# A change to a kernel

A Trainium2 kernel in raw Bass. Each change is traced through the code before it is run; then its result is given, and at the end why.

## The inputs

From the reference program:

~~~python
D_MODEL = 1024
BATCH = 1
SEQ = 256
DEPTH = 2
MEM_LEN = 256
EPS = 1e-6
SB_HEADS = 8
SB_HEAD_DIM = 64
SB_WIDTH = SB_HEADS * SB_HEAD_DIM
SB_BLOCK = 128
GLA_HEADS = 4
GLA_DK = 64
GLA_DV = 128
GLA_KW = GLA_HEADS * GLA_DK
GLA_VW = GLA_HEADS * GLA_DV
GLA_GATE_RANK = 16
GLA_GATE_TAU = 16.0
GLA_CHUNK = 64
CA_HEADS = 4
CA_HEAD_DIM = 128
CA_WIDTH = CA_HEADS * CA_HEAD_DIM
N_BRANCH = 3
IN_SPLITS = (SB_WIDTH, SB_WIDTH, SB_WIDTH, GLA_KW, GLA_KW, GLA_VW, GLA_GATE_RANK, GLA_VW, CA_WIDTH, N_BRANCH * D_MODEL)
IN_WIDTH = 3 * SB_WIDTH + 2 * GLA_KW + 2 * GLA_VW + GLA_GATE_RANK + CA_WIDTH + N_BRANCH * D_MODEL
D_FF = 2816
N_EXPERTS = 8
TOP_K = 2
D_FF_EXPERT = 3584
N_DENSE = (DEPTH + 1) // 2
N_MOE = DEPTH // 2
kernel_name = 'hybrid_sb_gla_memxattn_moe_trunk'
_drawn_inputs = setup_inputs
def setup_inputs(seed: int = 0) -> dict:
    key = jax.random.key(seed)
    ks = jax.random.split(key, 24)
    f32 = jnp.float32
    L = DEPTH
    def nrm(k, shape, fan_in):
        return jax.random.normal(k, shape, f32) * (fan_in ** -0.5)
    def gain(k, shape):
        return 1.0 + 0.1 * jax.random.normal(k, shape, f32)
    return {
        'x': jax.random.normal(ks[0], (BATCH, SEQ, D_MODEL), f32),
        'mem': jax.random.normal(ks[1], (BATCH, MEM_LEN, D_MODEL), f32),
        'mix_norm_g': gain(ks[2], (L, D_MODEL)),
        'w_in': nrm(ks[3], (L, D_MODEL, IN_WIDTH), D_MODEL),
        'sb_q_g': gain(ks[4], (L, SB_HEAD_DIM)),
        'sb_k_g': gain(ks[5], (L, SB_HEAD_DIM)),
        'gla_a_up': nrm(ks[6], (L, GLA_GATE_RANK, GLA_KW), GLA_GATE_RANK),
        'gla_a_b': 0.1 * jax.random.normal(ks[7], (L, GLA_KW), f32),
        'gla_o_g': gain(ks[8], (L, GLA_DV)),
        'ca_q_g': gain(ks[9], (L, CA_HEAD_DIM)),
        'ca_k_g': gain(ks[10], (L, CA_HEAD_DIM)),
        'mem_norm_g': gain(ks[11], (L, D_MODEL)),
        'w_mem_kv': nrm(ks[12], (L, D_MODEL, 2 * CA_WIDTH), D_MODEL),
        'w_br_sb': nrm(ks[13], (L, SB_WIDTH, D_MODEL), SB_WIDTH),
        'w_br_gla': nrm(ks[14], (L, GLA_VW, D_MODEL), GLA_VW),
        'w_br_ca': nrm(ks[15], (L, CA_WIDTH, D_MODEL), CA_WIDTH),
        'w_out': nrm(ks[16], (L, D_MODEL, D_MODEL), D_MODEL),
        'ffn_norm_g': gain(ks[17], (L, D_MODEL)),
        'ff_w_gate_up': nrm(ks[18], (N_DENSE, D_MODEL, 2 * D_FF), D_MODEL),
        'ff_w_down': nrm(ks[19], (N_DENSE, D_FF, D_MODEL), D_FF),
        'moe_w_router': nrm(ks[20], (N_MOE, D_MODEL, N_EXPERTS), D_MODEL),
        'moe_w_gate_up': nrm(ks[21], (N_MOE, N_EXPERTS, D_MODEL, 2 * D_FF_EXPERT), D_MODEL),
        'moe_w_down': nrm(ks[22], (N_MOE, N_EXPERTS, D_FF_EXPERT, D_MODEL), D_FF_EXPERT),
    }
def setup_inputs(seed=0):
    import zlib
    import numpy as np
    out = dict(_drawn_inputs(seed))
    spreads = {}
    factors = {'ca_q_g': 2.844}
    for name, (base, spread) in spreads.items():
        noise = np.random.default_rng([zlib.crc32(name.encode()), seed]).standard_normal(out[name].shape)
        drawn = base * np.exp(spread * noise) if base else spread * noise
        out[name] = __import__('jax').numpy.asarray(drawn.astype(out[name].dtype))
    for name, factor in factors.items():
        out[name] = (out[name] * factor).astype(out[name].dtype)
    return out
~~~

## The kernel

This version passes the check below. Parts that the changes do not touch are left out, as marked.

~~~python
from contextlib import ExitStack
import concourse.bass as bass
from concourse import mybir
F32 = mybir.dt.float32
F32R = mybir.dt.float32r
I32 = mybir.dt.int32
U32 = mybir.dt.uint32
ALU = mybir.AluOpType
ACT = mybir.ActivationFunctionType
AX = mybir.AxisListType
P = 128
SEQ, DM, MEM = 256, 1024, 256
NT = SEQ // P
KT = DM // P
# ... lines 15 to 21 left out
D_FF, EXPERTS, D_EXP = 2816, 8, 3584
# ... lines 23 to 34 left out
STEPS = D_EXP // BW
HT = BW // P
GU = KT * BW // SLAB
EXP_SLABS = STEPS * (2 * GU + HT)
CAP = P
OVER = 3
SLOTS = EXPERTS + OVER
# ... lines 42 to 54 left out
def product_table(w_in, w_mem_kv, w_br, w_out, ff_gu, ff_down, w_router):
# ... lines 56 to 60 left out
        p.before = [q for q in table if q.banks & banks][-3:]
# ... lines 62 to 77 left out
    def rows(name, layer, w, r, n, lhs, banks):
        slabs = [w[r + P * k:r + P * (k + 1), :] for k in range(n)]
        add(name, layer, "rows", lhs, slabs, DM, banks, "rows")
    for l in range(LAYERS):
# ... lines 82 to 87 left out
        for b in range(BRANCHES):
            for h in range(2):
                cols(f"gate{h}", l, w_in[l], C_GATE + b * DM + h * BW, BW, "xt1", "act")
# ... lines 91 to 102 left out
def trunk(nc, x_in, mem_in, mix_norm_g, w_in, sb_q_g, sb_k_g, gla_a_up, gla_a_b, gla_o_g, ca_q_g,
# ... lines 104 to 111 left out
    result = out[0].rearrange("(t p) d -> p t d", p=P)
    with ExitStack() as ctx:
# ... lines 114 to 120 left out
        xs = sb("xs", [P, NT, DM])
        hn = sb("hn", [P, NT, DM])
        gain = sb("gain", [P, DM])
        gates = sb("gates", [P, NT, DM])
# ... lines 125 to 150 left out
        xt0 = sb("xt0", [P, 2, KT, SEQ], F32R)
# ... lines 152 to 176 left out
        th = xt0[:, :, :, :].rearrange("p s k t -> p (s k t)").rearrange(
            "p (s t d) -> p s t d", s=2, t=NT)
        xg = r1[:, 0:2048].rearrange("p (s k c) -> p s k c", s=2, k=KT)
# ... lines 180 to 208 left out
        ps = ctx.enter_context(nc.psum_tensor("ps", [P, 4 * BW], F32))
        raw_ready = [sem(f"raw_ready{i}") for i in range(RAW)]
        hi_ready, lo_ready, slab_used = sem("hi_ready"), sem("lo_ready"), sem("slab_used")
# ... lines 212 to 235 left out
        r_const, r_hi, r_lo, r_logit, r_assign, r_wd, r_table = (sem(f"route_{n}") for n in (
            "consts", "tokens_hi", "tokens_lo", "logits", "assigned", "weights", "table"))
        sel_ready, gathered, xg_hi, xg_lo, selt_turned, selt_ready = (sem(n) for n in (
            "sel_ready", "gathered", "xg_hi", "xg_lo", "selt_turned", "selt_ready"))
        y_cleared = sem("y_cleared")
        e_silu, e_h, e_turned, e_hi, e_lo, y_hi, y_lo, scattered, added = (sem(n) for n in (
            "e_silu", "e_h", "e_turned", "e_hi", "e_lo", "y_hi", "y_lo", "scattered", "added"))
        stored = sem("stored")
# ... lines 244 to 326 left out
                    take(0)
                take(1)
                edge("end")
        def after_norm(p):
            return p is first_gate or p.name == "router"
        def nth_of(name, l):
            return [p.nth for p in table if p.name == name and p.layer == l][0]
        def acts_before(p):
            return sum(q.taker == "act" for q in table[:table.index(p)])
        def residual(name, l, t):
            q = [q for q in table if q.name == name and q.layer == l][-1]
            return NT * (q.nth - 1) + t + 1
        def head_number(p):
            return [q for q in table if q.name in NORMED].index(p) + 1
        def head_dim(p):
            return SB_DH if p.name in ("sb_q", "sb_k") else CA_DH
        def hidden_tile(p):
            c = [q for q in table if q.name == "ff_up"].index(p)
            part = [x for x in FF_PARTS if FF_BLOCKS[c] in x][0]
            return (FF_BLOCKS[c][0] - part[0][0]) // P
        @block.sync
        def _(sp):
            for t in range(NT):
                sp.dma_start(hn[:, t, :], memory_in[:, t, :]).then_inc(first_tile[t], 16)
            for s, src in enumerate(flat):
                if s == AHEAD - 1:
                    sp.dma_start(xs[:, :, :], tokens).then_inc(x_loaded, 16)
                if s >= RAW:
                    sp.wait_ge(lo_ready, s - RAW + 1)
                dst = raw_slot(s)[:, 0:sizes[s]]
                if len(src.shape) == 3:
                    dst = dst.rearrange("p (k n) -> p k n", k=src.shape[1])
                sp.dma_start(dst, src).then_inc(raw_ready[s % RAW], 16)
            def expert_slabs(e, i):
                gate_up = moe_gate_up[0].rearrange("e (k p) n -> e p k n", p=P)
                j = 0
                def load(src, k):
                    nonlocal j
                    dst, ready, _ = exp_slots[j % EXP_RAW]
                    sp.wait_ge(lo_ready, i * EXP_SLABS + (PRE + j - EXP_RAW + 1))
                    if j == GATES_SLOT:
                        sp.wait_ge(norm_done, NT * (3 * LAYERS))
                    if k > 1:
                        dst = dst.rearrange("p (k n) -> p k n", k=k)
                    sp.dma_start(dst, src).then_inc(ready, 16)
                    j += 1
                def cols(c):
                    n = SLAB // BW
                    for k in range(0, KT, n):
                        load(gate_up[bass.ds(e, 1), :, k:k + n, c:c + BW]
                             .rearrange("e p k n -> p (e k) n"), n)
                def rows(s):
                    for k in range(HT * s, HT * (s + 1)):
                        load(moe_down[0][bass.ds(e, 1), P * k:P * (k + 1), :]
                             .rearrange("e p n -> p (e n)"), 1)
                for s in range(STEPS):
                    cols(BW * s)
                    cols(D_EXP + BW * s)
                    if s > 0:
                        rows(s - 1)
                rows(STEPS - 1)
            sp.wait_ge(merge_step, NT * BRANCHES * LAYERS)
            with sp.Fori(0, EXPERTS) as e:
                expert_slabs(e, e)
            sp.wait_ge(r_table, 1)
            slots = sp.value_load(slot_i[0:1, 0:1], min_val=EXPERTS, max_val=SLOTS)
            with sp.If(slots > EXPERTS) as _:
                with sp.Fori(EXPERTS, slots) as i:
# ... lines 395 to 403 stand in the diff
            def link(ins):
                nonlocal steps
                steps += 1
                ins.then_inc(pool_step, 1)
                pool.wait_ge(pool_step, steps)
            gain_order = [g[l] for l in range(LAYERS) for g in (mem_norm_g, mix_norm_g, ffn_norm_g)]
            def load_gain(k):
                if k > 0:
                    pool.wait_ge(norm_done, NT * k)
                pool.dma_start(gain[:, :], gain_order[k].rearrange("(o d) -> o d", o=1)
                               .broadcast_to([P, DM])).then_inc(gain_loaded, 16)
            def start():
                load_gain(0)
                link(pool.memset(half[:, :], -0.5))
                link(pool.memset(ident[:, :], 0.0))
                pool.affine_select(out=ident[:, :], in_=ident[:, :], compare_op=ALU.not_equal,
                                   fill=1.0, base=0, pattern=[[-1, P]], channel_multiplier=1)\
                    .then_inc(consts, 1)
                pool.wait_ge(consts, 1)
                inverse_root()
                load_gain(1)
            def mixer_constants():
                link(pool.memset(a_up[:, :, :], 0.0))
                for l in range(LAYERS):
                    for i, (g, n) in enumerate(((sb_q_g, SB_DH), (sb_k_g, SB_DH), (gla_o_g, GLA_DV),
                                                (ca_q_g, CA_DH), (ca_k_g, CA_DH))):
                        for r in range(0, P, n):
                            pool.dma_start(head_gains[r:r + n, l, i:i + 1],
                                           g[l].rearrange("(d o) -> d o", o=1),
                                           allow_slow_non_contiguous=True).then_inc(gains_loaded, 16)
                    pool.dma_start(a_up[0:GATE_RANK, l, :], gla_a_up[l]).then_inc(gains_loaded, 16)
                    pool.dma_start(a_up[BIAS:BIAS + 1, l, :], gla_a_b[l]
                                   .rearrange("(o d) -> o d", o=1)).then_inc(gains_loaded, 16)
                link(pool.memset(gaT[:, :], 0.0))
                link(pool.memset(gaT[BIAS:BIAS + 1, :], 1.0))
                link(pool.memset(neg_tri[:, :], -1.0))
                link(pool.memset(neg_one[:, :], -1.0))
                link(pool.memset(cum_tri[:, :], 1.0 / GATE_TAU))
                link(pool.memset(rev_tri[:, :], 1.0 / GATE_TAU))
                link(pool.affine_select(out=neg_tri[:, :], in_=neg_tri[:, :], compare_op=ALU.is_ge,
                                        fill=0.0, base=0, pattern=[[-1, P]], channel_multiplier=1))
                link(pool.affine_select(out=cum_tri[:, :], in_=cum_tri[:, :], compare_op=ALU.is_ge,
                                        fill=0.0, base=0, pattern=[[1, P]], channel_multiplier=-1))
                link(pool.affine_select(out=rev_tri[:, :], in_=rev_tri[:, :], compare_op=ALU.is_gt,
                                        fill=0.0, base=0, pattern=[[-1, P]], channel_multiplier=1))
                link(pool.memset(cum_tri[0:GLA_CHUNK, GLA_CHUNK:P], 0.0))
                pool.memset(rev_tri[GLA_CHUNK:P, 0:GLA_CHUNK], 0.0).then_inc(consts, 1)
                pool.wait_ge(consts, 2)
            norms = 0
            def inverse_root():
                nonlocal norms
                for t in range(NT):
                    norms += 1
                    pool.wait_ge(norm_ms, norms)
                    pool.tensor_tensor(nrstd[:, t:t + 1], nms[:, t:t + 1], half[:, 0:1], ALU.pow)\
                        .then_inc(norm_rs, 1)
                    pool.wait_ge(norm_rs, norms)
            def memory(l):
                inverse_root()
                load_gain(3 * l + 1)
                yield
                yield
            def x_norm(l):
                inverse_root()
                if l == 0:
                    mixer_constants()
                load_gain(3 * l + 2)
# ... lines 471 to 473 left out
            def ffn_norm(l):
                inverse_root()
                if l + 1 < LAYERS:
                    load_gain(3 * l + 3)
                    pool.wait_ge(turn_ready, NT * TURNS * (l + 1))
                    pool.dma_start(hn[:, :, :], memory_in).then_inc(mem_reloaded, 16)
# ... lines 480 to 568 left out
        def _(act):
# ... lines 570 to 598 left out
            def turned(dst, banks, t):
# ... lines 600 to 602 left out
                act.activation(dst[:, 0, :, t * P:(t + 1) * P],
                               banks[:, t * DM:(t + 1) * DM].rearrange("p (k t) -> p k t", k=KT),
                               ACT.Copy).then_inc(turn_hi, 1)
            def start():
                for t in range(NT):
                    act.wait_ge(first_tile[t], 16)
                    square(hn, t)
# ... lines 610 to 612 left out
            def memory(l):
                act.wait_ge(mem_reloaded, 16)
                for t in range(NT):
                    square(hn, t)
# ... lines 617 to 620 left out
            def x_norm(l):
                if l == 0:
                    act.wait_ge(x_loaded, 16)
                for t in range(NT):
                    if l > 0:
                        act.wait_ge(taken["rows"], residual("ff_down", l - 1, t))
                    square(xs, t)
# ... lines 628 to 634 left out
            def edge(p, at):
# ... lines 636 to 639 left out
                elif p.name == "out" and at in ("tile0", "end"):
                    t = int(at == "end")
                    act.wait_ge(taken["rows"], residual("out", p.layer, t))
                    square(xs, t)
# ... lines 644 to 648 left out
            def product(p, side, finish):
# ... lines 650 to 663 left out
                dst, func = {"mem_v": (cv, ACT.Copy), "sb_v": (sv, ACT.Copy),
# ... lines 665 to 667 left out
                             "gate1": (gates[:, :, BW:DM], ACT.Sigmoid),
# ... lines 669 to 798 left out
            for t in range(NT):
                act.activation(th[:, 0, t, :], hn[:, t, :], ACT.Copy).then_inc(r_hi, 1)
            act.wait_ge(r_assign, 1)
            act.activation(wd, wd, ACT.Exp).then_inc(r_wd, 1)
            act.wait_ge(gathered, 1)
            act.activation(xg[:, 0, :, :].rearrange("p k c -> p (k c)"), ps[:, DM:2 * DM], ACT.Copy)\
                .then_inc(xg_hi, 1)
            act.preload_act_table_set("silu_and_others")
            act.wait_ge(r_table, 1)
            slots = act.value_load(slot_i[0:1, 0:1], min_val=EXPERTS, max_val=SLOTS)
            with act.Fori(0, slots) as i:
# ... lines 810 to 825 left out
                act.activation(ysp[:, 0, :], ps[:, 0:DM], ACT.Copy).then_inc(y_hi, 1)
                used = 0
                for s in range(STEPS + 1):
                    if s < STEPS:
# ... lines 830 to 833 left out
                        if s > 0:
                            act.wait_ge(e_h, i * STEPS + s)
# ... lines 836 to 840 left out
                    else:
                        act.wait_ge(e_turned, i * STEPS + s)
                        act.activation(hts[buf[s - 1]][:, 0, :, :].rearrange("p k c -> p (k c)"),
                                       pa[:, 3 * BW:4 * BW], ACT.Copy).then_inc(e_hi, 1)
                    if s < STEPS:
# ... lines 846 to 848 left out
                    if s == STEPS - 1:
                        act.wait_ge(gathered, i * 2 + 3)
                        act.activation(xg[:, 0, :, :].rearrange("p k c -> p (k c)"),
                                       ps[:, DM:2 * DM], ACT.Copy).then_inc(xg_hi, 1)
# ... lines 853 to 856 left out
            act.wait_ge(slab_used, slots * EXP_SLABS + PRE)
            act.activation(ysp[:, 0, :], ps[:, 0:DM], ACT.Copy).then_inc(y_hi, 1)
        @block.vector
        def _(dve):
# ... lines 861 to 867 left out
            def splits_until(n):
                nonlocal done
                while done < min(n, PRE):
                    s, w = done, sizes[done]
                    dve.wait_ge(hi_ready, s + 1)
                    dve.tensor_tensor(w_lo[:, s % SPLIT, 0:w], raw_slot(s)[:, 0:w],
                                      w_hi[:, s % SPLIT, 0:w].bitcast(F32), ALU.subtract)\
# ... lines 875 to 882 left out
            def mean_square(t):
                dve.wait_ge(norm_sq, norms + t + 1)
                dve.tensor_scalar(nms[:, t:t + 1], nms[:, t:t + 1], 1.0 / DM, EPS, ALU.mult,
                                  ALU.add).then_inc(norm_ms, 1)
            def normalise(src, t):
# ... lines 888 to 890 left out
                dve.scalar_tensor_tensor(out=hn[:, t, :], in0=src[:, t, :], scalar=nrstd[:, t:t + 1],
# ... lines 892 to 896 left out
            def turned(dst, banks, t):
# ... lines 898 to 900 left out
                dve.tensor_tensor(
                    dst[:, 1, :, t * P:(t + 1) * P],
                    banks[:, t * DM:(t + 1) * DM].rearrange("p (k t) -> p k t", k=KT),
                    dst[:, 0, :, t * P:(t + 1) * P].bitcast(F32), ALU.subtract)\
# ... lines 905 to 908 left out
            def start():
                for t in range(NT):
                    dve.wait_ge(first_tile[t], 16)
                    mean_square(t)
                    normalise(hn, t)
# ... lines 914 to 916 left out
            def memory(l):
# ... lines 918 to 920 left out
                for t in range(NT):
                    normalise(hn, t)
# ... lines 923 to 926 left out
            def x_norm(l):
# ... lines 928 to 932 left out
                for t in range(NT):
                    normalise(xs, t)
# ... lines 935 to 939 left out
            def ffn_norm(l):
                turned(xt0, ps, 0)
                normalise(xs, 1)
            def edge(p, at):
# ... lines 944 to 949 left out
                elif (p.name, at) == ("out", "two_used"):
                    normalise(xs, 0)
# ... lines 952 to 956 left out
            def take(p, t):
# ... lines 958 to 964 left out
                if p.name in ("out", "ff_down"):
                    dve.tensor_tensor(xs[:, t, :], quad(p)[:, t, :], xs[:, t, :], ALU.add)\
# ... lines 967 to 973 left out
                dst = hn if b == 0 else gates
# ... lines 975 to 979 left out
                else:
                    dve.tensor_tensor(hn[:, t, :], hn[:, t, :], gates[:, t, :], ALU.add)\
# ... lines 982 to 1026 left out
            def head_work(p):
# ... lines 1028 to 1041 left out
                for t in range(NT):
                    ins = dve.tensor_scalar(
                        dst[:, :, t * P:(t + 1) * P],
                        ps[:, DM + t * BW:DM + (t + 1) * BW].rearrange("p (a t) -> p a t", a=4),
# ... lines 1046 to 1053 left out
            def sb_work(l):
                for c in range(SB_HEADS // 2):
# ... lines 1056 to 1073 left out
                    link(dve.tensor_tensor(ot[0][:, 1, c, :], ps[:, 0:SEQ],
                                           ot[0][:, 0, c, :].bitcast(F32), ALU.subtract))
# ... lines 1076 to 1078 left out
            def gla_work(l):
# ... lines 1080 to 1085 left out
                dve.scalar_tensor_tensor(out=la.rearrange("p a b -> p (a b)"), in0=ps[:, 0:BW],
                                         scalar=0.0, in1=lg.rearrange("p a b -> p (a b)"),
                                         op0=ALU.min, op1=ALU.subtract).then_inc(gla_la, 1)
# ... lines 1089 to 1139 left out
                for t in range(NT):
                    cols = slice(t * P, (t + 1) * P)
                    dve.wait_ge(gla_hi, NT * l + t + 1)
                    link(dve.scalar_tensor_tensor(
# ... lines 1144 to 1146 left out
                        op0=ALU.mult, op1=ALU.subtract))
# ... lines 1148 to 1150 left out
            def ca_work(l):
# ... lines 1152 to 1154 left out
                                       ALU.max))
                dve.tensor_scalar(ms[:, 0:n], ms[:, 0:n], -CA_DH ** -0.5, None, ALU.mult)\
                    .then_inc(ca_max, 1)
                yield
                yield
                dve.wait_ge(ca_exp, l + 1)
                dve.sem_inc(side_free, 1)
                link(dve.reciprocal(rstd[:, 0:n], rstd[:, 0:n]))
                yield
                dve.tensor_tensor(probs, probs, rstd[:, 0:n].unsqueeze(2).broadcast_to([P, n, MEM]),
                                  ALU.mult).then_inc(ca_scaled, 1)
                yield
                visit()
                dve.tensor_copy(pT[:, 1, :, :].rearrange("p h t -> p (h t)"), ps[:, 2 * BW:4 * BW])\
                    .then_inc(ca_ptv, 1)
                dve.wait_ge(ca_pt, l + 1)
                dve.wait_ge(ca_ptv, l + 1)
                dve.sem_inc(side_free, 1)
                yield
                yield
                visit()
                dve.wait_ge(ca_hi, l + 1)
                link(dve.tensor_tensor(ot[0][:, 1, :, :].rearrange("p h t -> p (h t)"),
                                       ps[:, 0:2 * BW],
                                       ot[0][:, 0, :, :].rearrange("p h t -> p (h t)").bitcast(F32),
                                       ALU.subtract))
                dve.sem_inc(side_free, 1)
                dve.sem_inc(branch_lo, 1)
                yield
            blocks = 0
            def ff_work(width, k0):
                nonlocal blocks
                blocks += 1
                visit()
                n = width // P
                for t in range(NT):
                    cols = slice(t * P, (t + 1) * P)
                    dve.wait_ge(ff_hi, NT * (blocks - 1) + t + 1)
                    ins = dve.tensor_tensor(
                        ht[:, 1, k0:k0 + n, cols],
                        ps[:, t * BW:t * BW + width].rearrange("p (k t) -> p k t", k=n),
                        ht[:, 0, k0:k0 + n, cols].bitcast(F32), ALU.subtract)
                    ins.then_inc(ff_lo, 1)
                dve.wait_ge(ff_lo, NT * blocks)
                dve.sem_inc(side_free, 1)
                yield
            def side_work(p):
                l = p.layer
                for name in side_names(p):
                    yield name, (head_work(p) if name == "head" else sb_work(l) if name == "sb"
                                 else gla_work(l) if name == "gla" else ca_work(l) if name == "ca"
                                 else ff_work(p.width, hidden_tile(p)))
            in_order(side_work, product, {"start": start, "memory": memory, "x_norm": x_norm,
                                          "x_turn": x_turn, "ffn_tokens": ffn_norm})
            dve.wait_ge(r_const, 1)
            for t in range(NT):
                link(dve.max(top[:, t, :], logit[:, t, :]))
                link(dve.max_index(topu[:, t, :], top[:, t, :], logit[:, t, :]))
            link(dve.tensor_copy(topi, topu[:, :, :]))
            every = iota_e.unsqueeze(1).broadcast_to([P, NT, E])
            link(dve.tensor_tensor(pick1, every, topi[:, :, 0:1].broadcast_to([P, NT, E]),
                                   ALU.is_equal))
            link(dve.tensor_tensor(pick2, every, topi[:, :, 1:2].broadcast_to([P, NT, E]),
                                   ALU.is_equal))
            link(dve.tensor_tensor(wd.unsqueeze(2), top[:, :, 1:2], top[:, :, 0:1], ALU.subtract))
            dve.tensor_tensor(assign, pick1, pick2, ALU.add).then_inc(r_assign, 1)
            link(dve.memset(slot_pos, -1.0))
# ... lines 1222 to 1231 stand in the diff
                                          .rearrange("p (t e) -> p t e", t=NT), scalar=1.0,
                                          in1=assign, op0=ALU.add, op1=ALU.mult))
            link(dve.tensor_scalar(pos, pos, 1.0, None, ALU.subtract))
# ... lines 1235 to 1240 stand in the diff
            three = [P, OVER, E]
            link(dve.tensor_tensor(mk, oidx.unsqueeze(1).broadcast_to(three),
                                   order.unsqueeze(2).broadcast_to(three), ALU.is_equal))
            link(dve.tensor_tensor(mk, mk, over.unsqueeze(1).broadcast_to(three), ALU.mult))
# ... lines 1245 to 1253 stand in the diff
            link(dve.tensor_tensor(w2, w1, wd, ALU.mult))
            link(dve.tensor_tensor(pick1, pick1, w1.unsqueeze(2).broadcast_to([P, NT, E]), ALU.mult))
            link(dve.tensor_tensor(pick2, pick2, w2.unsqueeze(2).broadcast_to([P, NT, E]), ALU.mult))
            comb = slot_comb[:, :, 1:1 + E]
            link(dve.tensor_tensor(comb, pick1, pick2, ALU.add))
            for t in range(NT):
                link(dve.tensor_tensor(mtmp, mk, pos[:, t:t + 1, :].broadcast_to(three), ALU.mult))
                link(dve.tensor_reduce(slot_pos[:, t, E:SLOTS], mtmp, AX.X, ALU.add))
                link(dve.tensor_scalar(slot_pos[:, t, E:SLOTS], slot_pos[:, t, E:SLOTS], float(CAP),
                                       None, ALU.subtract))
# ... lines 1264 to 1269 stand in the diff
                dve.wait_ge(y_hi, n)
                dve.tensor_tensor(ysp[:, 1, :], ps[:, 0:DM], ysp[:, 0, :].bitcast(F32),
                                  ALU.subtract).then_inc(y_lo, 1)
            def add_slot(i):
                dve.wait_ge(scattered, i + 1)
                for t in range(NT):
                    q = (1 - t) * DM
                    dve.scalar_tensor_tensor(out=xs[:, t, :], in0=ps[:, q:q + DM],
                                             scalar=slot_comb[:, t, bass.ds(i, 1)],
                                             in1=xs[:, t, :], op0=ALU.mult, op1=ALU.add)\
                        .then_inc(added, 1)
            with dve.Fori(0, slots) as i:
                at = i * EXP_SLABS
                j = 0
                def expert_split(n):
                    nonlocal j
                    while j < min(n, EXP_SLABS):
                        s = PRE + j
                        dve.wait_ge(hi_ready, at + (s + 1))
                        dve.tensor_tensor(w_lo[:, s % SPLIT, :], exp_slots[j % EXP_RAW][0],
                                          w_hi[:, s % SPLIT, :].bitcast(F32), ALU.subtract)\
                            .then_inc(lo_ready, 1)
                        j += 1
                expert_split(AHEAD)
                output_lo(i + 1)
                used = 0
                for s in range(STEPS + 1):
                    if s < STEPS:
                        for _ in range(GU):
                            used += 1
                            expert_split(used + AHEAD)
                    if s > 0:
                        dve.wait_ge(e_hi, i * STEPS + s)
# ... lines 1303 to 1308 stand in the diff
                        for _ in range(GU):
                            used += 1
                            expert_split(used + AHEAD)
                        dve.wait_ge(slab_used, at + (PRE + used))
                        dve.wait_ge(e_silu, i * STEPS + (s + 1))
                        if s > 0:
                            dve.wait_ge(e_turned, i * STEPS + s)
                        dve.tensor_tensor(hb, pa[:, BW:2 * BW], hs, ALU.mult).then_inc(e_h, 1)
                    if s == 1:
                        dve.wait_ge(selt_turned, i + 1)
                        for t in range(NT):
                            dve.tensor_scalar(sel[:, t, :], iota_c[:, :],
                                              slot_pos[:, t, bass.ds(i + 1, 1)], None,
                                              ALU.is_equal).then_inc(sel_ready, 1)
                    if s > 0:
# ... lines 1324 to 1333 stand in the diff
        def _(pe):
            frees = 0
            def enter():
                nonlocal frees
                if frees:
                    pe.wait_ge(side_free, frees)
                frees += 1
            lhs_of = {"xt0": xt0, "xt1": xt1, "ot0": ot[0], "ot1": ot[1], "ht": ht}
            norms = turns = ffs = 0
            def turn_tokens(normed, banks, t):
                nonlocal norms, turns
                if banks is ps and t == 0:
                    enter()
                if normed:
                    norms += 1
                    pe.wait_ge(norm_done, norms)
                for k in range(KT):
                    ins = pe.transpose(banks[:, t * DM + k * P:t * DM + (k + 1) * P],
                                       hn[:, t, k * P:(k + 1) * P], ident[:, :])
                ins.then_inc(turn_ready, 1)
                turns += 1
            def start():
                pe.wait_ge(consts, 1)
                for t in range(NT):
                    turn_tokens(True, pa, t)
            def memory(l):
                yield
                last_up = [q for q in table if q.name == "ff_up"][-1]
                pe.wait_ge(taken["dve"], last_up.nth)
                for t in range(NT):
                    turn_tokens(True, pa, t)
                yield
            def x_norm(l):
                pass
            def x_turn(l):
                yield
                for t in range(NT):
                    turn_tokens(True, ps, t)
                yield
            def ffn_norm(l):
                turn_tokens(True, ps, 0)
            def merged_turn(l, t):
                pe.wait_ge(merge_step, NT * (BRANCHES * (l + 1) - 1) + t + 1)
                turn_tokens(False, ps, t)
            def passes(dst, hi, lo, m_hi, m_lo, first, last):
                pe.matmul(dst, hi, m_hi, start=first, stop=False)
                pe.matmul(dst, hi, m_lo, start=False, stop=False)
                return pe.matmul(dst, lo, m_hi, start=False, stop=last)
            def product(p, side, finish):
                if p.name == "ff_down":
                    enter()
                    pe.wait_ge(ff_lo, ffs * NT)
                if p.name.startswith("branch"):
                    pe.wait_ge(branch_lo, BRANCHES * p.layer + int(p.name[-1]) + 1)
                lhs = lhs_of[p.lhs]
                b = min(p.banks)
                kts = len(p.slabs) * max(1, SLAB // p.width) if p.width >= 256 else KT
                per = kts // len(p.slabs)
                def ready(tiles):
                    if p.kind == "cols":
                        banks = {b + t for t in tiles}
                    else:
                        banks = {b + 2 * t + c for t in tiles for c in range(2)}
                    for q in p.before:
                        both = q.banks & banks
                        if both and q.kind == "cols":
                            pe.wait_ge(taken[q.taker], q.nth)
# ... lines 1401 to 1405 left out
                def multiply(n, tiles):
                    s = p.first + n
                    pe.wait_ge(lo_ready, s + 1)
                    for kk in range(per):
                        k = n * per + kk
                        for t in tiles:
                            hi, lo = (lhs[:, h, k, t * P:(t + 1) * P] for h in range(2))
                            for c in range(0, p.width, BW):
# ... lines 1414 to 1417 left out
                                else:
                                    dst = (pa if b == 0 else ps)[:, t * DM + c:t * DM + c + w]
# ... lines 1420 to 1451 left out
            def head_work():
# ... lines 1453 to 1456 left out
                for t in range(NT):
                    headed += 1
                    pe.wait_ge(head_scaled, headed)
                    for a in range(4):
                        ins = pe.transpose(ps[:, DM + t * BW + a * P:DM + t * BW + (a + 1) * P],
# ... lines 1462 to 1593 left out
                ins.then_inc(side_ready, 1)
                yield
                yield
                yield
                yield
                enter()
                pe.wait_ge(ca_scaled, l + 1)
                for m in range(NT):
                    for t in range(NT):
                        for h in range(CA_HEADS):
                            at = m * 2 * BW + h * SEQ + t * P
                            ins = pe.transpose(ps[:, at:at + P],
                                               probs[:, t * CA_HEADS + h, m * P:(m + 1) * P],
                                               ident[:, :])
                ins.then_inc(side_ready, 1)
                yield
                yield
                enter()
                pe.wait_ge(ca_pt, l + 1)
                pe.wait_ge(ca_ptv, l + 1)
                for h in range(CA_HEADS):
                    for m in range(NT):
                        ins = mm(ps[:, h * SEQ:(h + 1) * SEQ], cv[:, m, h * CA_DH:(h + 1) * CA_DH],
                                 pT[:, m, h, :], h % 2 == 0 and m == 0, m == NT - 1)
                ins.then_inc(side_ready, 1)
                yield
            def ff_work(width):
                nonlocal ffs
                ffs += 1
                enter()
                pe.wait_ge(ff_h, ffs)
                for t in range(NT):
                    for a in range(width // P):
                        ins = pe.transpose(ps[:, t * BW + a * P:t * BW + (a + 1) * P],
                                           sq[:, t, a * P:(a + 1) * P], ident[:, :])
                ins.then_inc(side_ready, 1)
                yield
            def side_work(p):
                l = p.layer
                for name in side_names(p):
                    yield name, (head_work() if name == "head" else sb_work(l) if name == "sb"
                                 else gla_work(l) if name == "gla" else ca_work(l) if name == "ca"
                                 else ff_work(p.width))
            in_order(side_work, product, {"start": start, "memory": memory, "x_norm": x_norm,
                                          "x_turn": x_turn, "ffn_tokens": ffn_norm})
            enter()
            pe.wait_ge(r_assign, 1)
            mm(ps[:, 0:E], utri[:, :], assign[:, 0, :], True, True)
            mm(ps[:, E:2 * E], ones[:, :], assign[:, 0, :], False, False)
            mm(ps[:, E:2 * E], utri[:, :], assign[:, 1, :], False, True)
            mm(ps[:, 2 * E:3 * E], ones[:, :], assign[:, 0, :], False, False)
            mm(ps[:, 2 * E:3 * E], ones[:, :], assign[:, 1, :], False, True).then_inc(side_ready, 1)
            def gather(n, h):
                pe.wait_ge(sel_ready, n * NT + NT)
                for k in range(KT):
                    for t in range(NT):
                        ins = mm(ps[:, DM + k * P:DM + (k + 1) * P],
                                 th[:, h, t, k * P:(k + 1) * P], sel[:, t, :],
                                 k % 4 == 0 and t == 0, t == NT - 1)
                ins.then_inc(gathered, 1)
            def scatter(n):
                pe.wait_ge(selt_ready, n + 1)
                pe.wait_ge(y_lo, n + 1)
                for t in range(NT):
                    for c in range(2):
                        for h in range(2):
                            dst = (1 - t) * DM + c * BW
# ... lines 1661 to 1669 stand in the diff
            slots = pe.value_load(slot_i[0:1, 0:1], min_val=EXPERTS, max_val=SLOTS)
            with pe.Fori(0, slots) as i:
                at = i * EXP_SLABS
                j = 0
                def block_of(bank):
                    nonlocal j
                    n = SLAB // BW
                    for q in range(GU):
                        s = PRE + j
                        pe.wait_ge(lo_ready, at + (s + 1))
                        for kk in range(n):
                            k = q * n + kk
                            cols = slice(kk * BW, (kk + 1) * BW)
                            ins = passes(pa[:, bank * BW:(bank + 1) * BW], xg[:, 0, k, :],
                                         xg[:, 1, k, :], w_hi[:, s % SPLIT, cols],
                                         w_lo[:, s % SPLIT, cols], k == 0, k == KT - 1)
                        ins.then_inc(slab_used, 1)
                        j += 1
                def down(s):
                    nonlocal j
                    pe.wait_ge(e_lo, i * STEPS + (s + 1))
                    for k in range(HT):
                        q = PRE + j
                        pe.wait_ge(lo_ready, at + (q + 1))
                        for c in range(0, DM, BW):
                            ins = passes(ps[:, c:c + BW], hts[buf[s]][:, 0, k, :],
                                         hts[buf[s]][:, 1, k, :], w_hi[:, q % SPLIT, c:c + BW],
                                         w_lo[:, q % SPLIT, c:c + BW], s == 0 and k == 0,
                                         s == STEPS - 1 and k == HT - 1)
                        ins.then_inc(slab_used, 1)
                        j += 1
                for s in range(STEPS + 1):
                    if s == 0:
                        pe.wait_ge(xg_hi, i + 1)
                        pe.wait_ge(xg_lo, i + 1)
                    if s < STEPS:
                        if s > 0:
                            pe.wait_ge(e_silu, i * STEPS + s)
                        block_of(0)
                    if s == 0:
                        scatter(i)
                        for t in range(NT):
                            ins = pe.transpose(pa[:, 2 * BW + t * P:2 * BW + (t + 1) * P],
                                               sel[:, t, :].bitcast(F32), ident[:, :])
                        ins.then_inc(selt_turned, 1)
                    else:
                        pe.wait_ge(e_h, i * STEPS + s)
                        if s > 1:
                            pe.wait_ge(e_lo, i * STEPS + (s - 1))
                        for a in range(HT):
                            ins = pe.transpose(pa[:, 3 * BW + a * P:3 * BW + (a + 1) * P],
                                               hb[:, a * P:(a + 1) * P], ident[:, :])
                        ins.then_inc(e_turned, 1)
                    if s < STEPS:
                        block_of(1)
                    if s == 1:
# ... lines 1726 to 1736 stand in the diff
        "ffn_norm_g", "ff_w_gate_up", "ff_w_down", "moe_w_router", "moe_w_gate_up", "moe_w_down"]
def kernel(**inputs):
    import numpy as np
    from concourse import bacc
    from concourse.bass_utils import run_bass_kernel_spmd
    nc = bacc.Bacc("TRN2", target_bir_lowering=False, num_devices=1)
    arrays, args = {}, []
    for name in _INS:
        a = np.ascontiguousarray(inputs[name])
        arrays[f"in_{name}"] = a
        args.append(nc.dram_tensor(f"in_{name}", a.shape, mybir.dt.from_np(a.dtype),
                                   kind="ExternalInput").ap())
    out = nc.dram_tensor("out", [1, SEQ, DM], F32, kind="ExternalOutput").ap()
    trunk(nc, *args, out)
    return run_bass_kernel_spmd(nc, [arrays], core_ids=[0]).results[0]["out"]
~~~

## The check

Each version is built for the chip and then run in the instruction-level simulator with its race detector on. The run must end, and the outputs must be finite and agree with the reference within bounds. A version can fail by a data race, a semaphore race, a deadlock, NaN or inf, wrong values, a read of memory that it has not written, or a refusal by the build. The simulator fills memory that was never written with NaN and refuses most reads of bytes that still belong to an earlier tile.

## Change 1, to the kernel above

~~~diff
--- before.py
+++ after.py
@@ -395,9 +395,10 @@
                     e = sp.value_load(slot_i[0:1, bass.ds(i - (EXPERTS - 1), 1)], min_val=0,
                                       max_val=EXPERTS - 1)
                     expert_slabs(e, i)
-            sp.wait_ge(added, slots * NT + NT)
-            sp.dma_start(result, xs[:, :, :]).then_inc(stored, 16)
-            sp.wait_ge(stored, 16)
+            for t in range(NT):
+                sp.wait_ge(added, slots * NT + (t + 1))
+                sp.dma_start(result[:, t, :], xs[:, t, :]).then_inc(stored, 16)
+            sp.wait_ge(stored, NT * 16)
         @block.gpsimd
         def _(pool):
             steps = 0
@@ -1222,10 +1223,6 @@
             link(dve.memset(slot_comb, 0.0))
             link(dve.memset(ozero, 0.0))
             dve.memset(selT.bitcast(F32), 0.0).then_inc(selt_ready, 1)
-            for t in range(NT):
-                dve.wait_ge(r_hi, t + 1)
-                dve.tensor_tensor(th[:, 1, t, :], hn[:, t, :], th[:, 0, t, :].bitcast(F32),
-                                  ALU.subtract).then_inc(r_lo, 1)
             visit()
             pos = slot_pos[:, :, 0:E]
             link(dve.scalar_tensor_tensor(out=pos, in0=ps[:, 0:NT * E]
@@ -1235,6 +1232,10 @@
             for t in range(NT):
                 dve.tensor_scalar(sel[:, t, :], iota_c[:, :], slot_pos[:, t, 0:1], None,
                                   ALU.is_equal).then_inc(sel_ready, 1)
+            for t in range(NT):
+                dve.wait_ge(r_hi, t + 1)
+                dve.tensor_tensor(th[:, 1, t, :], hn[:, t, :], th[:, 0, t, :].bitcast(F32),
+                                  ALU.subtract).then_inc(r_lo, 1)
             link(dve.tensor_scalar(over, ps[:, NT * E:(NT + 1) * E], float(CAP), None, ALU.is_gt))
             link(dve.tensor_tensor_scan(oidx, over, ozero, 0.0, ALU.add, ALU.add))
             link(dve.tensor_scalar(slotf[:, 0:1], oidx[:, E - 1:E], float(E), None, ALU.add))
@@ -1245,9 +1246,6 @@
             link(dve.tensor_tensor(mtmp, mk, iota_e.unsqueeze(1).broadcast_to(three), ALU.mult))
             link(dve.tensor_reduce(slotf[:, 1:1 + OVER], mtmp, AX.X, ALU.add))
             dve.tensor_copy(slot_i[0:1, :], slotf[0:1, :]).then_inc(r_table, 1)
-            dve.wait_ge(gathered, 2)
-            dve.tensor_copy(xg[:, 1, :, :].rearrange("p k c -> p (k c)"), ps[:, DM:2 * DM])\
-                .then_inc(xg_lo, 1)
             dve.wait_ge(r_wd, 1)
             link(dve.tensor_scalar(w1, wd, 1.0, None, ALU.add))
             link(dve.reciprocal(w1, w1))
@@ -1264,6 +1262,9 @@
                 link(dve.tensor_tensor(mtmp, mk, comb[:, t:t + 1, :].broadcast_to(three), ALU.mult))
                 link(dve.tensor_reduce(slot_comb[:, t, 1 + E:1 + SLOTS], mtmp, AX.X, ALU.add))
             dve.memset(ps[:, 0:DM], 0.0).then_inc(y_cleared, 1)
+            dve.wait_ge(gathered, 2)
+            dve.tensor_copy(xg[:, 1, :, :].rearrange("p k c -> p (k c)"), ps[:, DM:2 * DM])\
+                .then_inc(xg_lo, 1)
             dve.wait_ge(r_table, 1)
             slots = dve.value_load(slot_i[0:1, 0:1], min_val=EXPERTS, max_val=SLOTS)
             def output_lo(n):
@@ -1303,6 +1304,10 @@
                         v = hts[buf[s - 1]][:, :, :, :].rearrange("p s k c -> p s (k c)")
                         dve.tensor_tensor(v[:, 1, :], pa[:, 3 * BW:4 * BW],
                                           v[:, 0, :].bitcast(F32), ALU.subtract).then_inc(e_lo, 1)
+                        if s == STEPS:
+                            dve.wait_ge(gathered, i * 2 + 4)
+                            dve.tensor_copy(xg[:, 1, :, :].rearrange("p k c -> p (k c)"),
+                                            ps[:, DM:2 * DM]).then_inc(xg_lo, 1)
                     else:
                         add_slot(i)
                     if s < STEPS:
@@ -1324,10 +1329,6 @@
                         for _ in range(HT):
                             used += 1
                             expert_split(used + AHEAD)
-                    if s == STEPS - 1:
-                        dve.wait_ge(gathered, i * 2 + 4)
-                        dve.tensor_copy(xg[:, 1, :, :].rearrange("p k c -> p (k c)"),
-                                        ps[:, DM:2 * DM]).then_inc(xg_lo, 1)
             output_lo(slots + 1)
             add_slot(slots)
         @block.tensor
@@ -1661,9 +1662,10 @@
                             ins = mm(ps[:, dst:dst + BW], selT[:, t * P:(t + 1) * P],
                                      ysp[:, h, c * BW:(c + 1) * BW], h == 0, h == 1)
                 ins.then_inc(scattered, 1)
-            pe.wait_ge(r_lo, NT)
+            pe.wait_ge(r_hi, NT)
             gather(0, 0)
             pe.wait_ge(xg_hi, 1)
+            pe.wait_ge(r_lo, NT)
             gather(0, 1)
             pe.wait_ge(xg_lo, 1)
             pe.wait_ge(r_table, 1)
@@ -1726,11 +1728,11 @@
                         pe.wait_ge(added, i * NT + NT)
                     if s == STEPS - 1:
                         gather(i + 1, 0)
+                    if s == STEPS:
+                        pe.wait_ge(xg_hi, i + 2)
+                        gather(i + 1, 1)
                     if s > 0:
                         down(s - 1)
-                    if s == STEPS - 1:
-                        pe.wait_ge(xg_hi, i + 2)
-                        gather(i + 1, 1)
             scatter(slots)
 _INS = ["x", "mem", "mix_norm_g", "w_in", "sb_q_g", "sb_k_g", "gla_a_up", "gla_a_b", "gla_o_g",
         "ca_q_g", "ca_k_g", "mem_norm_g", "w_mem_kv", "w_br_sb", "w_br_gla", "w_br_ca", "w_out",
~~~

### Trace

1. Hunks in the diff's order.
- SP tail: one store becomes two (`result[:, t, :]` from `xs[:, t, :]`), each after `added >= slots*NT + (t+1)`; final wait `stored >= 32`.
- DVE prologue: the `th[:, 1]` subtraction (reads `hn` and `th[:, 0]`, increments `r_lo`) moves from before `visit()` to after the two `sel` writes.
- DVE prologue: the first `xg[:, 1]` copy from `ps[:, DM:2*DM]`, with its wait `gathered >= 2`, moves from after `r_table` to after `y_cleared`.
- DVE loop: the `xg[:, 1]` copy moves from the end of s = STEPS-1 to s = STEPS, after `e_lo`.
- PE prologue: `r_hi >= NT` now stands before `gather(0, 0)`, and `r_lo >= NT` before `gather(0, 1)`.
- PE loop: `gather(i + 1, 1)` moves from after `down(STEPS-2)` to s = STEPS, before `down(STEPS-1)`.

2. Constants. BW = 512, SLAB = 1024 and KT = 8 fit the loops, which gives STEPS = 7, HT = 4, GU = 4 and EXP_SLABS = 84. `ps` is four banks: columns 0:1024 are banks 0 and 1 of `ps` (y), 1024:2048 are banks 2 and 3 (gather).

3. SP stores. `add_slot(i)` increments `added` once per t. Loop trips 0..slots-1 give 2*slots, and the final `add_slot(slots)` gives 2*slots+1 after `xs[:, 0]`, then 2*slots+2 after `xs[:, 1]`. With slots = 8 the waits are 17 and 18. Can the t = 0 store read `xs` while DVE still writes it? At 17 DVE writes only `xs[:, 1, :]`, which is disjoint. Both stores share `stored`; the Trainium skill's DMA page warns that partial counts of two DMAs in flight mix, but the only wait is for 32, the full sum of both. The slice keeps [P, DM] on both sides. Closed by `sp.wait_ge(stored, NT * 16)`.

4. PE prologue, `gather(0, 0)`. It reads `th[:, 0, t]` and `sel`. ACT writes `th[:, 0, t, :]` with `.then_inc(r_hi, 1)` twice, and `pe.wait_ge(r_hi, NT)` covers both. `sel` is covered by `sel_ready >= 2`. DVE may meanwhile write `th[:, 1]`, the other s half of `th`; both engines only read `th[:, 0]`. `gather(0, 1)` reads `th[:, 1]` after `r_lo >= 2`, so no unwritten half is read.

5. Did the old `r_lo` wait also guard the gather banks? Earlier takes and router work by DVE precede its `sel_ready` increments in program order, and `gather` still waits for those. DVE's reads of `ps[:, 0:NT*E]` and `ps[:, NT*E:(NT+1)*E]` lie in the first bank of `ps`; gather writes the last two. The PSUM page says collisions are per bank and quadrant, so these do not collide.

6. Could the `sel` writes now clobber `hn` before the subtraction reads it? The subtraction now follows `sel` and `pos`. `slot_pos`, `slot_comb` and `selT` were already memset before the subtraction. The definition of `sel` is left out, so an alias with `hn` cannot be ruled out from print; nothing printed shows one. ACT's write of `xg[:, 0]` can now also precede the subtraction, but that lies in `r1[:, 0:2048]`, while the subtraction touches `hn` and `xt0`, separate allocations unless `r1` overlays one of them; its definition is left out too.

7. Prologue cycle? DVE reaches `gathered >= 2` after needing `r_hi`, `r_wd` and side results. ACT does `r_hi`, then waits `r_assign`, gives `r_wd`, waits `gathered >= 1`, gives `xg_hi`. PE does gather 0 from `r_hi` and `sel_ready`, then needs `xg_hi >= 1` and `r_lo >= 2`, both given without `xg_lo`. So gathered reaches 2, DVE copies, `xg_lo` becomes 1, and PE leaves `pe.wait_ge(xg_lo, 1)`. `r_table` is set earlier on DVE. No cycle.

8. Work that used to follow `gathered >= 2`: w1, w2, pick1, pick2, `comb`, `mtmp`, `slot_pos[:, t, E:SLOTS]`, `slot_comb` and the memset of `ps[:, 0:DM]`. They now overlap gather's reads of `th` and `sel`. The memset is on banks 0 and 1 against PE on 2 and 3. `slot_comb` stays live through the loop beside `sel` and `th`, hence distinct. The storage of w1 and w2 is not printed. Does any consumer of `y_cleared` assume the copy has finished? `scatter(0)` writes banks 2 and 3, but PE passed `xg_lo >= 1` first. The reader of `y_cleared` is in left-out lines; its y banks are already zeroed when it fires.

9. Loop, trip i = 0, PE. At s = 6: block_of(0), transposes, block_of(1), `gather(1, 0)` (gathered = 3), `down(5)`. At s = 7: wait `e_h >= 7` and `e_lo >= 6`, transpose (e_turned = 7), wait `xg_hi >= 2`, `gather(1, 1)` (gathered = 4), then `down(6)` after `e_lo >= 7`.
ACT at s = 6 waits `gathered >= 3` and makes xg_hi = 2, without needing anything of PE's s = 7. ACT at s = 7 waits `e_turned >= 7` and gives e_hi = 7. DVE at s = 7 waits `e_hi >= 7`, gives e_lo = 7, waits `gathered >= 4`, then gives xg_lo = 2. `gather(1, 1)` stands before `down(6)`, so DVE's wait needs no later split.

10. Slab supply. By the end of s = 6 DVE's `used` is 7*8 + 6*4 = 80; `down(6)` takes slabs 80..83. Their remaining splits come after the new gathered wait, in `expert_split(used + AHEAD)`. PE does the gather before asking for those slabs, so the splits proceed. `down(5)` no longer sits behind an early DVE wait either. A middle trip, i = 3: the gathered waits are 9 (ACT) and 10 (DVE), and PE has made 2 + 2*3 = 8 before, then 9 and 10. The last, i = slots-1 = 7: 17 and 18. Exact.

11. Overwrites of `xg`. ACT overwrites `xg[:, 0]` after gathered 3, issued after s = 6's block_of(1), the last reader. DVE overwrites `xg[:, 1]` later still. Next trip PE waits `xg_hi >= i+1` and `xg_lo >= i+1`. `sel` for slot i+1 is rewritten only after `selt_turned >= i + 2`, which PE posts after `gather(i+1, 1)` in program order.

12. Banks at s = 7. DVE's e_lo reads `pa` bank 3, then copies `ps` banks 2 and 3; `down(6)` writes 0 and 1. Gather's start flag clears only banks 2 and 3, so down's accumulation survives being interleaved. The next transpose into `pa[:, 3*BW:4*BW]` follows `down(6)`'s `e_lo` wait.

13. After the last trip, can `scatter(slots)` overwrite banks 2 and 3 under DVE's final copy? PE does not wait `xg_lo >= slots+1`. It waits `y_lo >= slots+1`, which `output_lo(slots + 1)` posts on completion, queued behind the copy. The Trainium skill's VectorE page says a next op does not start until the pipe of the one before empties, though an op that is not held starts earlier; its warning concerns data visibility to a same-engine reader. Here the question is whether a whole-bank PSUM read can outlast a later DVE op, and the VectorE queue is strict FIFO. Between them also stands `dve.wait_ge(y_hi, n)`, where ACT waits for all `slab_used`, including `down(6)`. In the old order the copy stood before DVE's last `e_lo`, which PE awaits in `down(6)` before `scatter(slots)`, so this is the tightest place.

14. Weighing. No semaphore target is unreachable, each moved read has a producer wait, and banks stay separate. The riskiest new access is the final `xg[:, 1]` copy before `scatter(slots)`, closed by `pe.wait_ge(y_lo, n + 1)` behind the copy in DVE's queue. The hidden `sel` and `r1` placements are the residual doubt. The forecast is a pass; a data race would be the next likeliest.

Verdict before the run: it passes the check (chance of passing: 84 in 100).

### Result

The version passed the check.

## Why change 1 passed

A near version failed with a data race:

~~~text
RaceCondition: Single-core race (core 0)
READ(xt0) without proper synchronization with prior op WRITE(xt0) which is Activation instruction #452, but this READ is only synchronized with Activation instructions through #451.
Prior Instruction I-3228 : ACT Activation wait:S[slab_used]>=229 out=[dt.float32r@xt0_set:[[4096, 128], [1, 1024]]] in=[dt.float32@hn_set:[[2048, 128], [1, 1024]], 0, 1, 0] func=ActivationFunctionType.Copy  update:S[route_tokens_hi]++1
[cut]
~~~

From that version to this one:

~~~diff
--- before.py
+++ after.py
@@ -1305,4 +1305,8 @@
                         dve.tensor_tensor(v[:, 1, :], pa[:, 3 * BW:4 * BW],
                                           v[:, 0, :].bitcast(F32), ALU.subtract).then_inc(e_lo, 1)
+                        if s == STEPS:
+                            dve.wait_ge(gathered, i * 2 + 4)
+                            dve.tensor_copy(xg[:, 1, :, :].rearrange("p k c -> p (k c)"),
+                                            ps[:, DM:2 * DM]).then_inc(xg_lo, 1)
                     else:
                         add_slot(i)
@@ -1326,8 +1330,4 @@
                             used += 1
                             expert_split(used + AHEAD)
-                    if s == STEPS - 1:
-                        dve.wait_ge(gathered, i * 2 + 4)
-                        dve.tensor_copy(xg[:, 1, :, :].rearrange("p k c -> p (k c)"),
-                                        ps[:, DM:2 * DM]).then_inc(xg_lo, 1)
             output_lo(slots + 1)
             add_slot(slots)
@@ -1663,4 +1663,5 @@
                                      ysp[:, h, c * BW:(c + 1) * BW], h == 0, h == 1)
                 ins.then_inc(scattered, 1)
+            pe.wait_ge(r_hi, NT)
             gather(0, 0)
             pe.wait_ge(xg_hi, 1)
@@ -1728,9 +1729,9 @@
                     if s == STEPS - 1:
                         gather(i + 1, 0)
+                    if s == STEPS:
+                        pe.wait_ge(xg_hi, i + 2)
+                        gather(i + 1, 1)
                     if s > 0:
                         down(s - 1)
-                    if s == STEPS - 1:
-                        pe.wait_ge(xg_hi, i + 2)
-                        gather(i + 1, 1)
             scatter(slots)
 _INS = ["x", "mem", "mix_norm_g", "w_in", "sb_q_g", "sb_k_g", "gla_a_up", "gla_a_b", "gla_o_g",
~~~

The place most exposed was PE's first gather. It reads `th[:, 0, t]`, a view of `xt0` that ACT writes with `.then_inc(r_hi, 1)`. In the passing kernel PE waited `r_lo >= NT`. DVE posts `r_lo` only after its own `dve.wait_ge(r_hi, t + 1)`, so that one wait covered both halves. The change puts `r_lo` off until `gather(0, 1)` and moves the `sel` writes ahead of the subtraction, so `sel_ready` no longer implies that ACT has finished. `pe.wait_ge(r_hi, NT)` restores the order for the high half, and the later `r_lo` wait covers the low half.

The near version lacks exactly that line. Its message names an unsynchronized READ of `xt0` against the ACT Copy from `hn` that updates `route_tokens_hi`. The reader is cut off, but the printed code leaves `gather(0, 0)`: DVE's reads of `th[:, 0]` still follow its `r_hi` wait, and every later gather on PE follows the `r_lo` wait, so the loop lines that also differ cannot be what removed this race. The rule comes from the message and the code: a cross-engine read needs a wait from which the producer's completion follows, directly or through another engine. The overview page says the same, that engines synchronize only through semaphores.

The other lines that differ move the loop's low gather and its copy together. Their counts meet: in trip i PE brings `gathered` to `i * 2 + 4`, which DVE awaits.

The trace in hindsight. The forecast was right. Step 4 decided it, pairing the two `r_hi` increments with `pe.wait_ge(r_hi, NT)`.
Step 8 is false where it says "`scatter(0)` writes banks 2 and 3". With `dst = (1 - t) * DM + c * BW` it writes columns 1024 to 2047 for t = 0 and 0 to 1023 for t = 1, so all four banks of `ps`. The low banks are still guarded by `pe.wait_ge(y_lo, n + 1)`, whose increment DVE posts with its read of `ps[:, 0:DM]`.
Step 10 is false where it says "`down(5)` no longer sits behind an early DVE wait either". It never did: in the old order DVE's wait for `gathered` stood after the splits and the `e_lo` that `down(5)` needs, and PE ran `down(5)` before `gather(i + 1, 1)`.
Steps 6 and 8 rested on left-out storage (`sel`, `r1`, w1, w2) and an unprinted reader of `y_cleared`; the pass shows no fault there in the simulator. Step 13's queue argument passed the race detector; on a chip it is not run.

To carry over. When a consumer's wait on a second-stage semaphore is postponed, list every earlier producer of what is read which that wait covered indirectly, and check that a wait which still covers each, directly or through another engine, stands before the first read that was advanced.
